# A change to a kernel

A Trainium2 kernel in raw Bass. Each change is traced through the code before it is run; then its result is given, and at the end why.

## The inputs

From the reference program:

~~~python
D_MODEL = 1024
BATCH = 1
SEQ = 512
DEPTH = 2
HEAD_DIM = 64
N_HEADS = D_MODEL // HEAD_DIM
D_FF = 4 * D_MODEL
DECAY_LORA = 64
AAA_LORA = 64
GATE_LORA = 160
N_SHIFT_MIX = 6
BLOCK_Q = 128
N_A_LAYERS = DEPTH // 2
N_B_LAYERS = DEPTH - N_A_LAYERS
NORM_EPS = 1e-6
GN_EPS = 64e-5
DEPTH_2 = 1
N_HEADS_2 = 8
N_KV = 2
GQA = N_HEADS_2 // N_KV
CMP_BLOCK = 32
CMP_STRIDE = 16
SLC_BLOCK = 64
N_SLC = 16
WINDOW = 512
Q_BLOCK = 128
SLC_Q_BLOCK = 64
FORCE_SCORE = 1e4
SCALE = 1.0 / math.sqrt(HEAD_DIM)
CONV_WIDTH = D_MODEL
CONV_K = 3
D_FF_2 = 4 * D_MODEL
EPS = 1e-6
NEG_INF = -1e30
QW = N_HEADS_2 * HEAD_DIM
KVW = N_KV * HEAD_DIM
SPLITS = (QW, KVW, KVW, KVW, KVW, KVW, KVW, 3 * N_HEADS_2,
          CONV_WIDTH, CONV_WIDTH, CONV_WIDTH, D_MODEL, D_MODEL)
PROJ_WIDTH = sum(SPLITS)
SPLIT_POINTS = tuple(int(v) for v in np.cumsum(SPLITS)[:-1])
_drawn_inputs = setup_inputs
def setup_inputs(seed=0):
    out = dict(first_inputs(seed))
    for name, value in second_inputs(seed + 1).items():
        if name != "x":
            out[name + "_2"] = value
    return out
def setup_inputs(seed=0):
    import zlib
    import numpy as np
    out = dict(_drawn_inputs(seed))
    spreads = {}
    factors = {'rwkv_w1': 8.0,
     'rwkv_w2': 8.0,
     'rwkv_a0': 3.702,
     'rwkv_a1': 3.836,
     'rwkv_a2': 3.842,
     'rwkv_k_k': 3.873,
     'rwkv_k_a': 2.891,
     'rwkv_lnx_w': 3.375,
     'rwkv_lnx_b': 8.0,
     'kv_norm_g': 3.979,
     'k_norm_g': 7.141,
     'attn_norm_g': 7.238,
     'q_norm_g': 7.419,
     'q_norm_g_2': 6.502,
     'k_norm_g_2': 7.362,
     'cmp_pos_k_2': 8.0,
     'cmp_pos_v_2': 2.741}
    for name, (base, spread) in spreads.items():
        noise = np.random.default_rng([zlib.crc32(name.encode()), seed]).standard_normal(out[name].shape)
        drawn = base * np.exp(spread * noise) if base else spread * noise
        out[name] = __import__('jax').numpy.asarray(drawn.astype(out[name].dtype))
    for name, factor in factors.items():
        out[name] = (out[name] * factor).astype(out[name].dtype)
    return out
~~~

## The kernel

This version passes the check below. Parts that the changes do not touch are left out, as marked.

~~~python
from contextlib import ExitStack
import numpy as np
import concourse.bass as bass
from concourse import mybir
F32 = mybir.dt.float32
F32R = mybir.dt.float32r
ALU = mybir.AluOpType
ACT = mybir.ActivationFunctionType
AX = mybir.AxisListType.X
BF16 = mybir.dt.bfloat16
P = 128
T = 512
D = 1024
DT = D // P
HD = 64
NH = D // HD
FF = 4 * D
FT = FF // P
DOWNS = FT - 4
QT = T // P
TH = T // 2
C = 64
# ... lines 23 to 39 left out
START = {}
_n = 0
for _name, _c in PHASES:
    START[_name] = _n
# ... lines 44 to 46 left out
RAW = 4
SPL = 2
# ... lines 49 to 90 left out
    first = np.concatenate([c[n].reshape(P, -1) for n, _ in CONSTS], 1).astype(np.float32)
# ... lines 92 to 95 left out
    for row, group in ((HD, 0), (0, 1)):
# ... lines 97 to 107 left out
def build(nc, xT, stream, vecs, consts, consts2, cmpw, out):
# ... lines 109 to 112 left out
    full, tok, sq = [P, DT, T], [P, QT, D], [P, 2, DT, C]
    raw = at("raw", [P, RAW, D], zone(10))
    whi = at("whi", [P, SPL, DT, P], zone(11), F32R)
    wlo = at("wlo", [P, SPL, DT, P], zone(11, 8192), F32R)
# ... lines 117 to 123 left out
    rstd = at("rstd", [P, T], o + 192)
# ... lines 125 to 187 left out
    G = at("G", full, zone(6))
# ... lines 189 to 192 left out
    YH = at("YH", full, zone(1), F32R)
    YL = at("YL", full, zone(2), F32R)
    HH = at("HH", full, zone(4), F32R)
    HL = at("HL", full, zone(5), F32R)
    HQ = at("HQ", full, zone(6), F32R)
    LQ = at("LQ", full, zone(7), F32R)
    hidH = [at(f"hidH{b}", [P, 4, T], zone(6 + b), F32R) for b in range(2)]
    hidL = [at(f"hidL{b}", [P, 4, T], zone(6 + b, 8192), F32R) for b in range(2)]
    relT = at("relT", [P, 2, T], zone(8))
    sqrT = at("sqrT", [P, 2, T], zone(8, 4096))
    FH = at("FH", [P, 7, 4, P], zone(4), F32R)
    FL = at("FL", [P, 7, 4, P], zone(5), F32R)
    zT = [[relT[:, 0, :], relT[:, 1, :]], [at("relA", [P, T], zone(4, 14336))[:, :], at("relB", [P, T], zone(5, 14336))[:, :]]]
    XR = at("XR", full, zone(9))
# ... lines 207 to 211 left out
    KF = at("KF", full, zone(0))
    frow = at("frow", [P, T], zone(9, 8192))
    V2 = at("V2", tok, zone(2))
    QR = at("QR", full, zone(8))
    krow = at("krow", [P, T], zone(9))
    qrow = at("qrow", [P, T], zone(9, 6144))
    OH = at("OH", full, zone(8), F32R)
    OL = at("OL", full, zone(0), F32R)
    CC = at("CC", full, zone(6))
    CU = at("CU", full, zone(7))
    ZH = at("ZH", full, zone(0), F32R)
    ZL = at("ZL", full, zone(1), F32R)
    SG = at("SG", full, zone(8))
    MX = at("MX", full, zone(9))
    R1 = at("R1", full, zone(0))
# ... lines 227 to 241 left out
    MH = at("MH", full, zone(2), F32R)
    ML = at("ML", full, zone(7), F32R)
# ... lines 244 to 256 left out
    def c2(buf, name, i=0):
# ... lines 258 to 260 left out
        return buf["c2"][:, off:off + width]
    def mask(buf, name, i=0):
        return buf["msk"][:, 0:P] if name == "causal" else buf["msk"][:, P + i * CMPB:P + (i + 1) * CMPB]
# ... lines 264 to 284 left out
    with ExitStack() as ctx:
        sems = {}
        shared = {}
        tiles = 0
        for turn, (tag, n) in enumerate([("gn", DT), ("kn2", DT), ("qn2", DT), ("qk", 6)]):
            for what in ("sq", "sum", "spread", "used"):
                shared[f"{tag}_{what}"] = f"heads_{what}", tiles
            shared[f"{tag}_norm"] = "heads_norm", turn
            shared[f"{tag}_root"] = "heads_root", 2 * turn
            tiles += n
# ... lines 295 to 300 left out
        for name, first, value in (("fa_k_hi", "z_new", 40), ("fa_k_b", "z", 40), ("fa_k_lo", "q_new", 52), ("fa_rc", "gram_read", 40),
# ... lines 302 to 307 left out
                                   ("x_scaled", "kk_spread", 8), ("x_sum", "bo_spread", 8), ("x_form_hi", "tok_done", 24), ("x_form_lo", "k_scaled", 8)):
# ... lines 309 to 313 left out
        tiles = 0
        for phase in ("kv_k", "kv_f", "fox_q", "kv_v", "conv_c", "gate_x", "nsa_q", "nsa_kv", "nsa_g", "gate_y"):
            shared[phase] = "tile_read", tiles
            tiles += COUNT[phase]
# ... lines 318 to 320 left out
        def S(name):
            name = shared.get(name, (name, 0))[0]
            if name not in sems:
                sems[name] = ctx.enter_context(nc.semaphore(name))
            return sems[name]
        ps = ctx.enter_context(nc.psum_tensor("ps", [P, 8, T], F32))
# ... lines 327 to 334 left out
        PAIR_AT = [12, 14, 20, 22]
# ... lines 336 to 339 left out
        def pair_raw(m, r, tile, half):
            j = (START[f"mlp{m}"] + PAIR_AT[r] + tile) % RAW
            return raw[:, j, half * T:half * T + T]
# ... lines 343 to 351 left out
        SCALED = [0, 1, 2, 4, 5]
# ... lines 353 to 360 left out
        def _(sp):
            def half_of_x(j):
                sp.dma_start(X[:, 4 * j:4 * j + 4, :], xT[:, 4 * j:4 * j + 4, :]).then_inc(S(f"x_in{j}"), 16)
            def block_of_weights(b):
                sp.dma_start(raw[:, b, :], stream[b]).then_inc(S(f"raw_in{b}"), 16)
# ... lines 366 to 374 left out
            def rest(first, n, i=None):
                for j in range(n):
                    b = first + j if i is None else i * RAW + j
                    sp.wait_ge(S("split_ready"), b - (RAW - 1))
                    src = stream[b] if i is None else stream[bass.ds(b, 1)].squeeze(0)
                    sp.dma_start(raw[:, j, :], src).then_inc(S(f"raw_in{j}"), 16)
            pre = START["rwkv_o"] // RAW
            with sp.Fori(1, pre + 1) as i:
                rest(0, RAW, i)
            sp.wait_ge(S("rec_done"), 1)
            sp.dma_start(X[:, :, :], xT).then_inc(S("x_again"), 16)
            with sp.Fori(pre + 1, NBLK // RAW) as i:
                rest(0, RAW, i)
            rest(NBLK - NBLK % RAW, NBLK % RAW)
# ... lines 389 to 393 left out
        def _(pool):
            def split_hi(b, j, turn):
                s = SLOT.get(b, j % SPL) if isinstance(b, int) else j % SPL
                if isinstance(b, int) and b == START["out"] + 2:
                    pool.wait_ge(S("blk"), START["branch_a"] + 1)
                elif not isinstance(b, int) or b >= 2 * RAW and not 0 <= b - START["rwkv_o"] < 6:
                    pool.wait_ge(S("blk"), b - (SPL - 1))
                elif b - START["rwkv_o"] in range(4):
                    pool.wait_ge(S("rec_done"), 1)
                elif b - START["rwkv_o"] in (4, 5):
                    pool.wait_ge(S("blk"), b - 5)
                elif b in FREED:
                    pool.wait_ge(S("blk"), FREED[b])
                pool.wait_ge(S(f"raw_in{j}"), (turn + 1) * 16)
# ... lines 408 to 410 left out
                hi = whi[:, s, :, :]
                if isinstance(b, int) and b in APART:
                    hi = APART[b][0]
                pool.tensor_scalar(hi, raw[:, j, :].rearrange("p (k m) -> p k m", k=DT), 1.0, 0.0, ALU.mult, ALU.add)\
                    .then_inc(S("hi_ready"), 1)
                pool.wait_ge(S("hi_ready"), b + 1)
            def lo_apart(b, j):
                hi, lo = APART[b]
                pool.tensor_tensor(lo, raw[:, j, :].rearrange("p (k m) -> p k m", k=DT), hi.bitcast(F32), ALU.subtract)\
                    .then_inc(S("split_ready"), 1)
            def split_lo(j, a, z, b=None):
                s = SLOT.get(b, j % SPL)
                return pool.tensor_tensor(wlo[:, s, a:z, :], raw[:, j, a * P:z * P].rearrange("p (k m) -> p k m", k=z - a),
                                          whi[:, s, a:z, :].bitcast(F32), ALU.subtract)
            def split(b, j, turn):
                split_hi(b, j, turn)
                if isinstance(b, int) and b in APART:
                    lo_apart(b, j)
                else:
                    split_lo(j, 0, DT, b if isinstance(b, int) else None).then_inc(S("split_ready"), 1)
            def splits(first, end):
                for b in range(first, min(end, -(-first // RAW) * RAW)):
                    split(b, b % RAW, b // RAW)
                a, z = -(-first // RAW), end // RAW
                if z > a:
                    with pool.Fori(a, z) as i:
                        for j in range(RAW):
                            split(i * RAW + j, j, i)
                for b in range(max(first, max(a, z) * RAW), end):
                    split(b, b % RAW, b // RAW)
            for b in range(START["k"]):
                split(b, b % RAW, b // RAW)
            for b in range(START["k"], START["gate_up"]):
                split_hi(b, b % RAW, b // RAW)
            pool.wait_ge(S("split_ready"), START["gate_up"])
# ... lines 446 to 450 left out
            splits(START["gate_up"], START["rwkv_o"])
            y0 = START["rwkv_o"]
            for b in range(y0, y0 + 4):
                split_hi(b, b % RAW, b // RAW)
            pool.wait_ge(S("split_ready"), y0 + 2)
            lo_apart(y0 + 2, 2)
            lo_apart(y0 + 3, 3)
            for b in range(y0 + 4, y0 + 6):
                split_hi(b, b % RAW, b // RAW)
            pool.wait_ge(S("split_ready"), y0 + 5)
            split_lo(1, 0, DT, y0 + 5).then_inc(S("split_ready"), 1)
            def form_lows(m, i, r):
                for p in range(7):
                    pool.wait_ge(*count("form_hi", 7 * pair_number(m, i, r) + p + 1))
                    low = pool.tensor_tensor(FL[:, p, :, :], form_source(m, r, p), FH[:, p, :, :].bitcast(F32), ALU.subtract)
                    low.then_inc(count("form_lo", 0)[0] if p < 5 else S("split_ready"), 1)
                pool.sem_inc(S("hi_ready"), 2)
            def split_down(m, i, o):
                b = START[f"mlp{m}"] + o + 16 * i
                for j in range(4):
                    slot, turn = (START[f"mlp{m}"] + o + j) % RAW, (START[f"mlp{m}"] + o + j) // RAW + 4 * i
                    pool.wait_ge(S("blk"), b + j - (5 if j < 2 else 1))
                    pool.sem_inc(S("split_turn"), 1)
                    pool.wait_ge(S(f"raw_in{slot}"), (turn + 1) * 16)
                    pool.sem_inc(S("split_turn"), 1)
                    pool.tensor_scalar(whi[:, slot % SPL, :, :], raw[:, slot, :].rearrange("p (k m) -> p k m", k=DT), 1.0, 0.0, ALU.mult, ALU.add)\
                        .then_inc(S("hi_ready"), 1)
                    pool.wait_ge(S("hi_ready"), b + j + 1)
                    split_lo(slot, 0, DT).then_inc(S("split_ready"), 1)
            def mlp_splits(m):
                with pool.Fori(0, 3) as i:
                    form_lows(m, i, 0)
                    form_lows(m, i, 1)
                    split_down(m, i, 16)
# ... lines 485 to 491 stand in the diff
                per_pair = len([x for x in units if x[1] == 0])
                def stack(p, hp, normalised):
                    if new is not None:
                        pool.wait_ge(*count(new, p + 1))
                    if p == 0 and hp == 0:
                        pool.wait_ge(S("split_ready"), last_split)
                    elif p < 2 and normalised == 0:
# ... lines 499 to 531 left out
            def fox_splits(p, v):
                b = START["kv_v"] + 4 + p
                j = b % RAW
                if v == 1:
                    split_hi(b, j, b // RAW)
                elif v == 3:
                    split_lo(j, 0, DT // 2).then_inc(S("lo_half"), 1)
                    pool.wait_ge(S("lo_half"), p + 1)
# ... lines 540 to 546 stand in the diff
            def nsa_splits(p, v):
                n, part, _ = gate_slot(12 * p + v)
                b = GATES + 1 + n
                j = b % RAW
                if part == 0:
                    split_hi(b, j, b // RAW)
                elif part == 1:
                    split_lo(j, 0, DT // 2).then_inc(S("lo_half"), 1)
                elif part == 2:
                    pool.wait_ge(S("lo_half"), 9 + n)
                    split_lo(j, DT // 2, DT).then_inc(S("split_ready"), 1)
            def first_gate():
                pool.wait_ge(*count("na_q_nat", 2))
                split(GATES, GATES % RAW, GATES // RAW)
                pool.wait_ge(S("g3_read"), 1)
            attend("na", NSA, A2, lambda p: R1[:, p, :], GATES, gate_of, beside=nsa_splits, first=first_gate)
            third = START["out"] + 2
# ... lines 564 to 570 stand in the diff
        NMIX = 24
        def mix_of(n):
            return (0, n) if n < DT else (1 + n % 2, (n - DT) // 2)
        def mix_parts(n):
            m, i = mix_of(n)
            if m == 2:
                return mixVH[:, i, :], mixVL[:, i, :]
            return mixH[:, i % 2, :], mixL[:, i % 2, :]
# ... lines 579 to 591 left out
        def _(pe):
            def three(acc, w, hi, lo, start, stop):
                s, k = w
                pe.matmul(acc, whi[:, s, k, :], hi, start=start, stop=False)
                pe.matmul(acc, whi[:, s, k, :], lo, start=False, stop=False)
                return pe.matmul(acc, wlo[:, s, k, :], hi, start=False, stop=stop)
# ... lines 598 to 621 left out
            def lora_up(first, end):
                if first == 0:
                    pe.wait_ge(S("split_ready"), START["lora_up"] + 1)
# ... lines 625 to 639 left out
            for n, b in enumerate(SCALED):
                pe.wait_ge(S("split_ready"), b + 1)
# ... lines 642 to 653 left out
            for p in range(2):
                for i in range(DT):
# ... lines 656 to 658 left out
                    pe.wait_ge(S("split_ready"), b + 1)
                    for t in range(DT):
# ... lines 661 to 665 left out
                        mm = three(ps[:, e, :], (b % SPL, e), *mix_parts(n), i == 0, i == 7)
# ... lines 667 to 671 left out
            def tokens(u):
# ... lines 673 to 677 left out
                elif 0 < u < 8:
                    pe.wait_ge(S("tok_a"), u)
                elif u in (8, 9):
                    pe.wait_ge(S("tok_a"), u - 1)
                elif u in (10, 11):
                    pe.wait_ge(S("kk_used"), DT)
                elif 12 <= u < 20:
                    pe.wait_ge(S("tok_a"), u - 3)
                elif u >= 20 and u % 2 == 0:
                    pe.wait_ge(S("tok_a"), 16 + (u - 20) // 2 + 1)
                elif u >= 20:
# ... lines 689 to 705 left out
            for e in range(DT):
                b = START["v"] + e
                pe.wait_ge(S("split_ready"), b + 1)
                pe.wait_ge(S("rkv_read"), 8 + e + 1 if e < 4 else 16 + e - 3)
                for k in range(DT):
                    mm = three(ps[:, e % 4, :], (b % SPL, k), mixVH[:, k, :], mixVL[:, k, :], k == 0, k == DT - 1)
# ... lines 712 to 892 left out
            def ready(b):
                pe.wait_ge(S("split_ready"), b + 1)
            def linear(phase, hi, lo, lo_sem, read, before, norm=None, between=None):
                start, n = START[phase], COUNT[phase]
                (lo_sem, lo0), (read, read0) = lo_sem, read
                def bank_read(j):
                    for sem, tiles in before:
                        mine = [k + 1 for k in range(tiles) if k % 4 == j]
                        pe.wait_ge(*count(sem, mine[-1] if mine else tiles))
                def tile(b, j, s, e=None, first=False):
# ... lines 903 to 905 left out
                    else:
                        pe.wait_ge(*count(read, read0 + e - 3))
# ... lines 908 to 927 left out
                    steps(0, 6, DT).then_inc(S("blk"), 1)
                    steps(1, 2, DT).then_inc(S("blk"), 1)
# ... lines 930 to 948 left out
            def mlp(m, norm, hi, lo):
                base = START[f"mlp{m}"]
                def up(b, g, first=False, free=True):
# ... lines 952 to 957 left out
                    for j in range(4):
# ... lines 959 to 961 left out
                        if free:
                            pe.wait_ge(S("rel"), 8 * m + g * 4 + j - 3)
# ... lines 964 to 968 left out
                            steps(0, 6, DT).then_inc(S("blk"), 1)
                        else:
                            steps(j, 2 if first and j == 1 else 0, DT).then_inc(S("blk"), 1)
                        if first and j == 1:
                            norm_mean(norm)
                def pair_up(i, r):
                    Q, b = pair_number(m, i, r), pair_block(m, i, r)
                    if r == 0:
                        pe.wait_ge(S("rel"), 8 * m + 8)
                    for p, (bank, start) in enumerate([(0, True), (1, True), (2, True), (3, True), (0, False), (2, False), (3, False)]):
# ... lines 979 to 982 left out
                        else:
                            pe.wait_ge(S("split_ready"), b + p - 4)
# ... lines 985 to 992 left out
                def down(b, g, buf, first=False, last=False):
                    for j in range(4):
                        if j == 0:
                            pe.wait_ge(S("hid"), FT * m + g * 4 + 4)
# ... lines 997 to 1020 left out
            g0, y0 = START["gate_up"], START["rwkv_o"]
# ... lines 1022 to 1106 left out
            def attend(tag, units, B, keys_of, values_of, bias_rows, after, outs, beside=None, second=None):
# ... lines 1108 to 1130 left out
                def turn(u):
                    pe.wait_ge(*count(f"{tag}_pn", u + 1))
                    if u:
                        pe.wait_ge(*count(f"{tag}_pt", u))
                    w = min(P, keys(u))
                    for hp in range(2):
                        if hp:
                            pe.wait_ge(*count(f"{tag}_pnp", u + 1))
                            if u:
                                pe.wait_ge(*count(f"{tag}_ptd", u))
                        for j in range((keys(u) + P - 1) // P):
                            mm = pe.transpose(ps[0:w, 4 + hp, j * P:(j + 1) * P], B["P"][:, 2 * (u % 2) + hp, j * P:j * P + w], ident)
                        mm.then_inc(count(f"{tag}_t", 0)[0], 1)
# ... lines 1144 to 1215 left out
            for j in range(DT // 2):
# ... lines 1217 to 1222 left out
                for o in range(2):
                    for k in range(DT // 2):
                        if j == 0 and o == 0:
                            pe.wait_ge(*count("fa_out_lo", DT // 2 + k + 1))
                        mm = three(ps[:, 4 + 2 * (j % 2) + o, :], (b % SPL, DT // 2 * o + k), OH[:, DT // 2 + k, :], OL[:, DT // 2 + k, :],
# ... lines 1228 to 1255 left out
            def gate_step(g, bank, k):
# ... lines 1257 to 1259 left out
                mm = three(ps[:, bank, :], (b % SPL, k), HH[:, k, :], HL[:, k, :], k == 0, k == DT - 1)
# ... lines 1261 to 1318 left out
            for j in range(4):
# ... lines 1320 to 1322 left out
                wide_tiles(b, b % SPL, j, 0, (NHi, lambda k: NLo[k // 2][:, k % 2, :]), None if j < 2 else ("mixed", 2 * j - 2),
                           count("na_out_lo", 4) if j == 0 else None, "ba_half")
            o0 = START["out"]
            def out_part(e, first, end):
                for k in range(first, end):
                    if e == 0:
                        pe.wait_ge(S("lo_mx"), k + 1)
                    mm = three(ps[:, e % 4, :], ((o0 + e) % SPL, k), MH[:, k, :], ML[:, k, :], k == 0, k == DT - 1)
# ... lines 1331 to 1350 left out
        def _(act):
# ... lines 1352 to 1361 left out
            def norm_squares(n, tag=None, gain=None, g0=0, hi=None):
                for i in range(DT):
# ... lines 1364 to 1371 left out
                    mark(act.activation(tmp[i % 2][:, :], X[:, i, :], ACT.Square), "norm_sq")
            def norm_root(n):
# ... lines 1374 to 1377 left out
                mark(act.activation(rstd[:, :], ps[:, 4, :], ACT.Sqrt, scale=1.0 / D, bias=epsn[:, 0:1]), "norm_root")
            act.wait_ge(S("vec_in"), 16)
            act.wait_ge(S("consts_set"), 1)
            for i in range(DT):
# ... lines 1382 to 1384 left out
                mark(act.activation(tmp[i % 2][:, :], X[:, i, :], ACT.Square), "norm_sq")
# ... lines 1386 to 1402 left out
            def rkv_read(p, e):
                dst = (Kk, Rr)[p]
# ... lines 1405 to 1408 left out
                mark(act.activation(dst[:, e, :], ps[:, e, :], ACT.Copy), "rkv_read")
# ... lines 1410 to 1457 left out
            def kk_square(i):
# ... lines 1459 to 1461 left out
                mark(act.activation(tmp[i % 2][:, :], KN[:, i, :], ACT.Square), "kk_sq")
# ... lines 1463 to 1471 left out
            mark(act.activation(rstd[0:112, :], ps[0:112, 4, :], ACT.Sqrt), "kk_norm")
# ... lines 1473 to 1532 left out
            def head_squares(tag, n, src, after):
                for i in range(n):
                    act.wait_ge(*count(after[0], after[1] + i))
                    if i >= 2:
                        act.wait_ge(*count(f"{tag}_sum", i - 1))
                    mark(act.activation(tmp[i % 2][:, :], src(i), ACT.Square), f"{tag}_sq")
            def head_root(tag, n, bank_, bias, rows=rstd):
                act.wait_ge(*count(f"{tag}_sum", n))
# ... lines 1541 to 1560 stand in the diff
                        act.wait_ge(*count("x_scaled", DT * m + DT))
                        src = XR[:, 0:4, 0:TH] if p == 0 else XR[:, 4:8, TH:T]
                    else:
                        act.wait_ge(*count("x_sum", 5 * m + n))
                        src = BF[p][:, :, :]
                    mark(act.activation(BH[p][:, :, :], src, ACT.Copy), "x_form_hi")
                def form_high(i, r, p):
                    Q, b = pair_number(m, i, r), pair_block(m, i, r)
                    if r == 0:
                        act.wait_ge(S("blk"), base + 8)
# ... lines 1571 to 1593 left out
                def square(i, r, o):
# ... lines 1595 to 1598 left out
                    act.wait_ge(S("hid"), FT * m + g * 4 + j - 1)
                    act.activation(sqrT[:, o, :], zT[r % 2][o], ACT.Square).then_inc(S("full"), 1)
                def hidden_high(i, r, o):
                    g, j = 2 * i + 2 + r // 2, 2 * (r % 2) + o
                    act.wait_ge(S("full"), FT * m + g * 4 + j + 1)
                    act.activation(hidH[r // 2][:, j, :], sqrT[:, o, :], ACT.Copy).then_inc(S("hidhi"), 1)
                def turn_of_pairs(i, r):
# ... lines 1606 to 1619 left out
                    square(i, r, 1)
                    hidden_high(i, r, 0)
                    hidden_high(i, r, 1)
                    first_quarter(i, n)
                    second_quarter(i, n)
                    second_tile(i, n)
                    square(i, n, 0)
# ... lines 1627 to 1641 stand in the diff
            act.wait_ge(S("y_done"), NCH)
            act.sem_inc(S("rec_done"), 1)
            mark(act.activation(sgH[:, :, :], sgF[:, :, :], ACT.Copy), "sg_hi")
            for i in range(DT):
                act.wait_ge(S("gn_c"), i + 1)
                mark(act.activation(bon[:, i, :] if i < 6 else tmp[i - 6][:, :], Rr[:, i, :], ACT.Square), "gn_sq")
            head_root("gn", DT, 5, epsg)
# ... lines 1649 to 1688 left out
            def attend(tag, units, B, src, dst, extras, outs, beside=None, stacked=False):
# ... lines 1690 to 1717 left out
                def output(p):
                    act.wait_ge(*count(f"{tag}_pv", (p + 1) * per_pair))
                    mark(act.activation(dst[:, p, :], ps[:, outs[p % len(outs)], :], ACT.Copy), f"{tag}_out_hi")
# ... lines 1721 to 1795 left out
            mark(act.activation(KS[:, 0, 0:CMPN], KC[:, 0:CMPN], ACT.Square), "kc_sq")
# ... lines 1797 to 1841 left out
        def _(dve):
# ... lines 1843 to 1859 left out
            def norm_recip(n):
                dve.wait_ge(S("norm_root"), n + 1)
                link(dve.reciprocal(rstd[:, :], rstd[:, :]))
# ... lines 1863 to 1869 left out
            def mixed_weights(b):
                j, turn = SCALED[b] % RAW, SCALED[b] // RAW
                dve.wait_ge(S(f"raw_in{j}"), 16 * (turn + 1))
                mu = vec[:, VOFF["mu"]:VOFF["mu"] + 48].rearrange("p (m k) -> p k m", k=DT)
                om = omu[:, :].rearrange("p (m k) -> p k m", k=DT)
                if b < 2:
                    w = raw[:, j, :].rearrange("p (k h m) -> p k h m", k=DT, h=2)
                    mark(dve.tensor_tensor(w, w, (om, mu)[b][:, :, 1:5:3].unsqueeze(3).to_broadcast([P, DT, 2, LORA]), ALU.mult), "mixed_weights")
                elif b < 4:
                    w = raw[:, j, :].rearrange("p (k m) -> p k m", k=DT)
                    mark(dve.tensor_tensor(w, w, (om, mu)[b - 2][:, :, 5:6].to_broadcast([P, DT, P]), ALU.mult), "mixed_weights")
                else:
                    w = raw[:, j, :].rearrange("p (k m) -> p k m", k=DT)
                    link(dve.tensor_tensor(w[:, :, 0:32], w[:, :, 0:32], om[:, :, 5:6].to_broadcast([P, DT, 32]), ALU.mult))
                    mark(dve.tensor_tensor(w[:, :, 32:64], w[:, :, 32:64], mu[:, :, 5:6].to_broadcast([P, DT, 32]), ALU.mult), "mixed_weights")
            def x_lo(i):
                dve.wait_ge(S("x_hi"), i + 1)
                mark(dve.scalar_tensor_tensor(XL[:, i, :], X[:, i, :], vcol("norm_g", i), XH[:, i, :].bitcast(F32), ALU.mult, ALU.subtract), "x_lo")
            link(dve.tensor_scalar(oka[:, :], vec[:, VOFF["k_a"]:VOFF["k_a"] + DT], -1.0, 1.0, ALU.mult, ALU.add))
            mixed_weights(0)
            def normed(i):
                mark(dve.scalar_tensor_tensor(H[:, i, :], X[:, i, :], vcol("norm_g", i), rstd[:, :], ALU.mult, ALU.mult), "h_ready")
# ... lines 1892 to 1901 left out
            for b in range(2):
                dve.wait_ge(S("blk"), b + 1)
                link(dve.tensor_tensor(loF[:, :] if b == 0 else loS[:, 0, :], ps[:, b, :], rstd[:, :], ALU.mult))
# ... lines 1905 to 1908 left out
            mark(dve.tensor_tensor(loL[:, :], loF[:, :], loH[:, :].bitcast(F32), ALU.subtract), "lo_split")
# ... lines 1910 to 1919 left out
            def mix_lo(n):
# ... lines 1921 to 1923 left out
                link(dve.tensor_tensor(lo, mixM[:, n % 2, :], hi.bitcast(F32), ALU.subtract), "mix_lo")
            def low_part(b):
                j, s = b % RAW, b % SPL
                dve.wait_ge(S("hi_ready"), b + 1)
                dve.tensor_tensor(wlo[:, s, :, :], raw[:, j, :].rearrange("p (k m) -> p k m", k=DT),
                                  whi[:, s, :, :].bitcast(F32), ALU.subtract).then_inc(S("split_ready"), 1)
            def gate_lora_a():
                dve.wait_ge(S("blk"), 3)
                link(dve.tensor_tensor(sgF[:, 0, :], ps[:, 2, :], rstd[:, :], ALU.mult))
                dve.wait_ge(S("blk"), 4)
                link(dve.tensor_tensor(loS[:, 1, :], ps[:, 3, :], rstd[:, :], ALU.mult), "g_read")
            def gate_lora_b():
                dve.wait_ge(S("blk"), 5)
                link(dve.tensor_tensor(sgF[0:32, 1, :], ps[0:32, 5, :], rstd[0:32, :], ALU.mult))
                link(dve.tensor_tensor(loS[0:32, 2, :], ps[32:64, 5, :], rstd[32:64, :], ALU.mult), "g_read")
# ... lines 1939 to 1994 left out
            def low_rows(rows, src, name):
                for r in (slice(32, 48), slice(96, 112)):
                    mark(dve.tensor_tensor(rows[r, :], src[r, :], rows[r, :].bitcast(F32), ALU.subtract), name)
            def key_root():
                dve.wait_ge(S("kk_norm"), 1)
                link(dve.tensor_scalar(rstd[0:112, :], rstd[0:112, :], 1e-12, None, ALU.max))
                link(dve.reciprocal(rstd[0:112, :], rstd[0:112, :]))
                link(dve.tensor_copy(kkR[0:112, :], rstd[0:112, :]))
                low_rows(kkR, rstd, "kk_root")
# ... lines 2004 to 2083 left out
            def split_input(i, gain, g0, hi, lo):
                dve.wait_ge(S("normed_hi"), ticks.get("normed_lo", 0) + 1)
                mark(dve.scalar_tensor_tensor(lo[:, i, :], X[:, i, :], vcol(gain, g0 + i), hi[:, i, :].bitcast(F32), ALU.mult, ALU.subtract), "normed_lo")
# ... lines 2087 to 2098 left out
            def scaled(phase, dst, factor=None, only=None):
                for e in range(COUNT[phase]) if only is None else [only]:
                    dve.wait_ge(S("blk"), START[phase] + e + 1)
                    mark(dve.tensor_tensor(dst(e), ps[:, e % 4, :], (rstd if factor is None else factor)[:, :], ALU.mult), phase)
            def head_recip(tag, low, factor=None, rows=rstd):
# ... lines 2104 to 2109 left out
            def mlp(m, norm, after=None):
                base = START[f"mlp{m}"]
                gain = [("mlp_g", 0), ("mlp_g", 8), ("norm2", 0)][m]
                def x_scaled(e):
                    mark(dve.scalar_tensor_tensor(XR[:, e, :], X[:, e, :], vcol(gain[0], gain[1] + e), rstd[:, :], ALU.mult, ALU.mult), "x_scaled")
                XQ = {(a, c): XR[:, 4 * a - 4:4 * a, TH * c - TH:TH * c] for a in (1, 2) for c in (1, 2)}
                def x_sum(p):
                    if p == 1:
                        dve.wait_ge(*count("x_scaled", DT * m + DT))
                    out = BF[p][:, :, :]
                    if p == 1:
                        ins = dve.tensor_tensor(out, XQ[1, 1], XQ[2, 2], ALU.add)
                    elif p == 2:
                        ins = dve.scalar_tensor_tensor(out, XQ[1, 1], -1.0, XQ[1, 2], ALU.mult, ALU.subtract)
                    elif p == 4:
                        ins = dve.tensor_tensor(out, XQ[2, 1], XQ[1, 1], ALU.subtract)
                    elif p == 5:
                        ins = dve.tensor_tensor(out, XQ[1, 2], XQ[2, 2], ALU.subtract)
                    else:
                        ins = dve.scalar_tensor_tensor(out, XQ[2, 1], -1.0, XQ[2, 2], ALU.mult, ALU.subtract)
                    mark(ins, "x_sum")
                def x_form_low(p):
                    src = XQ[1, 1] if p == 0 else XQ[2, 2] if p == 3 else BF[p][:, :, :]
                    dve.wait_ge(*count("x_form_hi", 7 * m + p + 1))
                    mark(dve.tensor_tensor(BL[p][:, :, :], src, BH[p][:, :, :].bitcast(F32), ALU.subtract), "x_form_lo")
                def form_sum(i, r, n):
                    Q, b = pair_number(m, i, r), pair_block(m, i, r)
                    j, turn = (base + PAIR_AT[r] + (n > 0)) % RAW, (base + PAIR_AT[r] + (n > 0)) // RAW + 4 * i
                    if n < 2:
                        dve.wait_ge(S(f"raw_in{j}"), (turn + 1) * 16)
                    if n == 0:
                        dve.wait_ge(S("split_ready"), b - 6)
# ... lines 2142 to 2147 left out
                def difference(i, r):
# ... lines 2149 to 2151 left out
                    dve.tensor_tensor(V, ps[:, 1, 0:TH], M2, ALU.subtract).then_inc(count("chain", 0)[0], 1)
# ... lines 2153 to 2157 left out
                def fourth_quarter(i, r):
# ... lines 2159 to 2161 left out
                    dve.wait_ge(S("full"), FT * m + 4 * (2 * i + 2 + r // 2))
                    dve.tensor_tensor(zT[r % 2][1][:, TH:T], ps[:, 3, 0:TH], VT, ALU.subtract).then_inc(count("chain", 0)[0], 1)
# ... lines 2164 to 2166 left out
                def third_quarter(i, r):
                    dve.wait_ge(S("blk"), pair_block(m, i, r) + 2)
                    dve.tensor_tensor(zT[r % 2][1][:, 0:TH], V, ps[:, 3, 0:TH], ALU.subtract).then_inc(count("chain", 0)[0], 1)
                def hidden_low(i, r, o):
                    g, j = 2 * i + 2 + r // 2, 2 * (r % 2) + o
                    dve.wait_ge(S("hidhi"), FT * m + g * 4 + j + 1)
                    dve.tensor_tensor(hidL[r // 2][:, j, :], sqrT[:, o, :], hidH[r // 2][:, j, :].bitcast(F32), ALU.subtract).then_inc(S("hid"), 1)
                def group_of_pairs(i, r):
# ... lines 2175 to 2181 left out
                    form_sum(i, n, 3)
                    second_quarter(i, r)
                    third_quarter(i, r)
                    difference(i, n)
                    hidden_low(i, r, 0)
                    difference_and_third(i, n)
                    hidden_low(i, r, 1)
# ... lines 2189 to 2211 stand in the diff
                        for o in range(2):
                            e = 2 * j + o
                            ins = dve.tensor_tensor(X[:, e, :], X[:, e, :], ps[:, 4 + 2 * (j % 2) + o, :], ALU.add)
                            if last:
                                mark(ins, "x_up")
                            elif o:
                                ins.then_inc(S("down"), 1)
                        if last and norm < 5:
                            split_input(2 * j, *after)
# ... lines 2221 to 2234 stand in the diff
                    for n in range(4):
                        form_sum(i, 0, n)
                    add(base + 8 + i * 16, tiles=[2, 3])
                    group_of_pairs(i, 0)
                    add(base + 16 + i * 16, tiles=[0])
                    hidden_low(i, 1, 0)
                    hidden_low(i, 1, 1)
                    add(base + 16 + i * 16, tiles=[1])
                    for n in range(4):
                        form_sum(i, 2, n)
                    add(base + 16 + i * 16, tiles=[2, 3])
                    group_of_pairs(i, 2)
                    add(base + 24 + i * 16, tiles=[0])
                    hidden_low(i, 3, 0)
                    hidden_low(i, 3, 1)
                    add(base + 24 + i * 16, tiles=[1])
                add(base + 56, tiles=[2, 3])
                add(base + 60, last=True)
            dve.wait_ge(S("sg_hi"), 1)
            mark(dve.tensor_tensor(sgL[:, :, :], sgF[:, :, :], sgH[:, :, :].bitcast(F32), ALU.subtract), "sg_split")
# ... lines 2255 to 2257 left out
            def out_low(b, hi, lo):
                dve.wait_ge(S("hi_ready"), b + 1)
                dve.tensor_tensor(lo, raw[:, b % RAW, :].rearrange("p (k m) -> p k m", k=DT), hi.bitcast(F32), ALU.subtract)\
                    .then_inc(S("split_ready"), 1)
            y0 = START["rwkv_o"]
            for e in range(2):
                out_low(y0 + e, *APART[y0 + e])
# ... lines 2265 to 2267 left out
            for n in range(DT + 2):
# ... lines 2269 to 2272 left out
                if 0 <= i:
                    dve.wait_ge(S("y_hi"), i + 1)
                    mark(dve.tensor_tensor(YL[:, i, :], tmp[i % 2][:, :], YH[:, i, :].bitcast(F32), ALU.subtract), "y_lo")
# ... lines 2276 to 2283 left out
            dve.wait_ge(S("split_ready"), y0 + 4)
            out_low(y0 + 4, whi[:, 0, :, :], wlo[:, 0, :, :])
# ... lines 2286 to 2297 left out
            def values_scaled(e, bank):
# ... lines 2299 to 2301 left out
                mark(dve.tensor_tensor(tmp[e % 2][:, :], ps[:, bank, :], rstd[:, :], ALU.mult), "kv_v")
            for e in range(DT):
                scaled("fox_q", lambda e: QR[:, e, :], only=e)
                if e == 1:
                    dve.wait_ge(S("f_log"), 1)
                    link(dve.scalar_tensor_tensor(frow[0:16, :], ssq[0:16, :], 0.0, frow[0:16, :], ALU.min, ALU.subtract))
# ... lines 2308 to 2321 left out
            mark(dve.tensor_tensor(fbiasR[:, 1, :], fbias[:, :], fbiasR[:, 0, :].bitcast(F32), ALU.subtract), "f_bias_lo")
            values_scaled(0, 0)
            def first_stack(hp):
                h = data(hp)
                dve.wait_ge(*count("fa_k_hi", hp + 1))
                mark(dve.tensor_tensor(KSA[across(hp), 0, hp, :], KF[h, 0, :], KSA[h, 0, hp, :].bitcast(F32), ALU.subtract), "fa_k_lo")
                dve.wait_ge(*count("fa_q_nat", hp + 1))
                mark(dve.tensor_tensor(AF["QB"][h, 0, hp, :], QR[h, 0, :], AF["QA"][h, 0, hp, :].bitcast(F32), ALU.subtract), "fa_q_lo")
# ... lines 2330 to 2339 left out
            def attend(tag, units, B, src, dst, lo, outs, gate=None, fox_keys=None, beside=None, stacked=False):
# ... lines 2341 to 2344 left out
                def queries(p, heads=(0, 1)):
                    for hp in heads:
                        h = data(hp)
                        if fox_keys is not None:
                            dve.wait_ge(*count("fa_k_hi", 2 * p + hp + 1))
                            mark(dve.tensor_tensor(KSA[across(hp), p % 2, hp, :], fox_keys(p)[h, :], KSA[h, p % 2, hp, :].bitcast(F32), ALU.subtract), "fa_k_lo")
                        dve.wait_ge(*count(f"{tag}_q_nat", 2 * p + hp + 1))
                        mark(dve.tensor_tensor(B["QB"][h, p % 2, hp, :], src(p)[h, :], B["QA"][h, p % 2, hp, :].bitcast(F32), ALU.subtract), f"{tag}_q_lo")
# ... lines 2353 to 2380 left out
                def output(p):
                    dve.wait_ge(*count(f"{tag}_out_hi", p + 1))
                    mark(dve.tensor_tensor(lo(p), ps[:, outs[p % len(outs)], :], dst[:, p, :].bitcast(F32), ALU.subtract), f"{tag}_out_lo")
# ... lines 2384 to 2411 left out
            def fox_added(e, bank):
                if e % 2:
                    dve.wait_ge(S("blk"), START["fox_o"] + e // 2 + 1)
# ... lines 2415 to 2422 left out
            for j in range(DT // 2):
                dve.wait_ge(S("blk"), START["fox_o"] + DT // 2 + j + 1)
# ... lines 2425 to 2434 left out
            link(dve.tensor_tensor(ssq[:, :], rstd[:, :], rstd[:, :], ALU.mult))
            scaled("conv_c", lambda e: CC[:, e, :], ssq)
            def taps(e):
# ... lines 2438 to 2440 left out
                link(dve.tensor_tensor(CC[:, e, :], CC[:, e, :], rstd[:, :], ALU.mult))
# ... lines 2442 to 2447 left out
            for e in range(DT):
# ... lines 2449 to 2453 left out
                mark(dve.tensor_tensor(ZL[:, e, :], tmp[e % 2][:, :], ZH[:, e, :].bitcast(F32), ALU.subtract), "z_lo")
# ... lines 2455 to 2467 left out
            def gate_scaled(g, bank):
# ... lines 2469 to 2472 left out
                mark(dve.tensor_tensor(SG[:, g % DT, :], ps[:, bank, :], rstd[:, :], ALU.mult), name)
# ... lines 2474 to 2500 left out
            for hp in range(2):
                dve.wait_ge(S("kc_hi"), hp + 1)
                mark(dve.tensor_tensor(KCA[across(hp), hp, :], KC[data(hp), :], KCA[data(hp), hp, :].bitcast(F32), ALU.subtract), "kc_done")
            for i in range(2):
                for hp in range(2):
                    dve.wait_ge(S("k2_hi"), 2 * i + hp + 1)
                    mark(dve.tensor_tensor(K2A[across(hp), i, hp, :], tmp[i][data(hp), :], K2A[data(hp), i, hp, :].bitcast(F32), ALU.subtract), "k2_lo")
# ... lines 2508 to 2513 left out
            for hp in range(2):
                h = data(hp)
                dve.wait_ge(*count("na_q_nat", hp + 1))
                mark(dve.tensor_tensor(A2["QB"][h, 0, hp, :], R1[h, 0, :], A2["QA"][h, 0, hp, :].bitcast(F32), ALU.subtract), "na_q_lo")
# ... lines 2518 to 2526 left out
            for j in range(4):
                for o in range(2):
# ... lines 2529 to 2537 left out
                    mark(dve.scalar_tensor_tensor(ML[:, e, :], MX[:, e, :], 0.5, MH[:, e, :].bitcast(F32), ALU.mult, ALU.subtract), "lo_mx")
            third = START["out"] + 2
            dve.wait_ge(S("hi_ready"), third + 1)
            dve.tensor_tensor(woL[:, :, :], raw[:, third % RAW, :].rearrange("p (k m) -> p k m", k=DT), woH[:, :, :].bitcast(F32), ALU.subtract)\
                .then_inc(S("split_ready"), 1)
# ... lines 2543 to 2594 left out
    first, second = constants()
# ... lines 2596 to 2606 left out
~~~

## The check

Each version is built for the chip and then run in the instruction-level simulator with its race detector on. The run must end, and the outputs must be finite and agree with the reference within bounds. A version can fail by a data race, a semaphore race, a deadlock, NaN or inf, wrong values, a read of memory that it has not written, or a refusal by the build. The simulator fills memory that was never written with NaN and refuses most reads of bytes that still belong to an earlier tile.

## Change 1, to the kernel above

~~~diff
--- before.py
+++ after.py
@@ -485,7 +485,7 @@
                     form_lows(m, i, 2)
                     form_lows(m, i, 3)
                     split_down(m, i, 24)
-            splits(y0 + 6, START["mlp0"] + 12)
+            splits(y0 + 6, START["mlp0"] + 4)
             mlp_splits(0)
             splits(START["mlp0"] + 60, START["kv_v"] + 4)
             def attend(tag, units, B, src, last_split, gate=None, keys=None, beside=None, first=None, new=None):
@@ -540,7 +540,7 @@
                     split_lo(j, DT // 2, DT).then_inc(S("split_ready"), 1)
             attend("fa", FOX, AF, lambda p: QR[:, p, :], START["kv_v"] + 4, keys=lambda p: KF[:, p, :], beside=fox_splits, new="qn2_used")
             GATES = START["gate_y"] + BEFORE_PAIRS - 2
-            splits(START["fox_o"] + 4, START["mlp1"] + 12)
+            splits(START["fox_o"] + 4, START["mlp1"] + 4)
             mlp_splits(1)
             splits(START["mlp1"] + 60, GATES)
             pool.wait_ge(*count("qk_used", 4))
@@ -564,7 +564,7 @@
             splits(START["branch_a"] + 1, third)
             split_hi(third, third % RAW, third // RAW)
             pool.wait_ge(S("split_ready"), third + 1)
-            splits(third + 1, START["mlp2"] + 12)
+            splits(third + 1, START["mlp2"] + 4)
             mlp_splits(2)
             splits(START["mlp2"] + 60, NBLK)
         MIXES = [2, 0, 3]
@@ -1541,20 +1541,53 @@
                 mark(act.activation(rows[0:112, :], ps[0:112, bank_, :], ACT.Sqrt, scale=1.0 / HD, bias=bias[0:112, 0:1]), f"{tag}_norm")
             def mlp(m, norm):
                 base = START[f"mlp{m}"]
-                def group(b, g, first=False):
-                    for j in range(5):
-                        if g == 1:
-                            for p in ((), (0, 1), (2,), (3, 4), (5,))[j]:
-                                x_form_high(p)
-                        if j < 4:
-                            act.wait_ge(S("rel"), 8 * m + g * 4 + j + 1)
-                            if not (first and j < 2):
-                                act.wait_ge(S("hid"), FT * m + g * 4 + j - 1)
-                            act.activation(sqrT[:, j % 2, :], relT[:, j % 2, :], ACT.Square).then_inc(S("full"), 1)
-                        if j:
-                            act.wait_ge(S("full"), FT * m + g * 4 + j)
-                            dst = hid_of(g)
-                            act.activation(dst[:, j - 1, :], sqrT[:, (j - 1) % 2, :], ACT.Copy).then_inc(S("hidhi"), 1)
+                def weight_high(o):
+                    b = base + o
+                    act.wait_ge(S("split_ready"), b)
+                    act.wait_ge(S("blk"), b - (SPL - 1))
+                    act.wait_ge(S(f"raw_in{b % RAW}"), (b // RAW + 1) * 16)
+                    act.activation(whi[:, b % SPL, :, :], raw[:, b % RAW, :].rearrange("p (k m) -> p k m", k=DT), ACT.Copy).then_inc(S("hi_ready"), 1)
+                def squared(g, j):
+                    act.wait_ge(S("rel"), 8 * m + g * 4 + j + 1)
+                    if g or j >= 2:
+                        act.wait_ge(S("hid"), FT * m + g * 4 + j - 1)
+                    act.activation(sqrT[:, j % 2, :], relT[:, j % 2, :], ACT.Square).then_inc(S("full"), 1)
+                def square_high(g, j):
+                    act.wait_ge(S("full"), FT * m + g * 4 + j + 1)
+                    act.activation(hidH[g][:, j, :], sqrT[:, j % 2, :], ACT.Copy).then_inc(S("hidhi"), 1)
+                def first_group():
+                    weight_high(4)
+                    squared(0, 0)
+                    squared(0, 1)
+                    square_high(0, 0)
+                    squared(0, 2)
+                    square_high(0, 1)
+                    weight_high(5)
+                    squared(0, 3)
+                    square_high(0, 2)
+                    square_high(0, 3)
+                def second_group():
+                    weight_high(6)
+                    squared(1, 0)
+                    weight_high(7)
+                    squared(1, 1)
+                    square_high(1, 0)
+                    x_form_high(0)
+                    x_form_high(1)
+                    weight_high(8)
+                    squared(1, 2)
+                    square_high(1, 1)
+                    x_form_high(2)
+                    x_form_high(3)
+                    weight_high(9)
+                    squared(1, 3)
+                    square_high(1, 2)
+                    x_form_high(4)
+                    square_high(1, 3)
+                    x_form_high(5)
+                    x_form_high(6)
+                    weight_high(10)
+                    weight_high(11)
                 def x_form_high(p):
                     n = (0, 1, 3, None, 2, 4, 5)[p]
                     if p in (0, 3):
@@ -1627,15 +1660,8 @@
                     square(i, n, 1)
                     hidden_high(i, n, 0)
                     hidden_high(i, n, 1)
-                parity = [0]
-                def hid_of(g):
-                    return hidH[parity[0]]
-                def turn(b, g, buf, first=False):
-                    parity[0] = buf
-                    group(b, g, first)
-                turn(base, 0, 0, first=True)
-                turn(base + 4, 1, 1)
-                x_form_high(6)
+                first_group()
+                second_group()
                 with act.Fori(0, 3) as i:
                     turn_of_pairs(i, 0)
                     turn_of_pairs(i, 2)
@@ -2189,23 +2215,58 @@
                     fourth_quarter(i, n)
                     second_quarter(i, n)
                     third_quarter(i, n)
-                def squares(b, g, buf, first=False):
-                    for j in range(5):
-                        if g == 1:
-                            for job, p in (((x_sum, 1), (x_sum, 4)), ((x_sum, 2),), ((x_form_low, 0),), ((x_sum, 5),), ((x_sum, 6),))[j]:
-                                job(p)
-                        elif j:
-                            x_scaled(2 * j - 2)
-                            x_scaled(2 * j - 1)
-                        if j < 4:
-                            dve.wait_ge(S("blk"), b + j + 1)
-                            if not (first and j < 2):
-                                dve.wait_ge(S("full"), FT * m + g * 4 + j - 1)
-                            dve.scalar_tensor_tensor(relT[:, j % 2, :], ps[:, j, :], 0.0, rstd[:, :], ALU.max, ALU.mult).then_inc(S("rel"), 1)
-                        if j:
-                            dve.wait_ge(S("hidhi"), FT * m + g * 4 + j)
-                            dve.tensor_tensor(hidL[buf][:, j - 1, :], sqrT[:, (j - 1) % 2, :], hidH[buf][:, j - 1, :].bitcast(F32),
-                                              ALU.subtract).then_inc(S("hid"), 1)
+                def weight_low(o):
+                    b = base + o
+                    dve.wait_ge(S("hi_ready"), b + 1)
+                    dve.tensor_tensor(wlo[:, b % SPL, :, :], raw[:, b % RAW, :].rearrange("p (k m) -> p k m", k=DT), whi[:, b % SPL, :, :].bitcast(F32),
+                                      ALU.subtract).then_inc(S("split_ready"), 1)
+                def read(g, j):
+                    dve.wait_ge(S("blk"), base + 4 * g + j + 1)
+                    if g or j >= 2:
+                        dve.wait_ge(S("full"), FT * m + g * 4 + j - 1)
+                    dve.scalar_tensor_tensor(relT[:, j % 2, :], ps[:, j, :], 0.0, rstd[:, :], ALU.max, ALU.mult).then_inc(S("rel"), 1)
+                def square_low(g, j):
+                    dve.wait_ge(S("hidhi"), FT * m + g * 4 + j + 1)
+                    dve.tensor_tensor(hidL[g][:, j, :], sqrT[:, j % 2, :], hidH[g][:, j, :].bitcast(F32), ALU.subtract).then_inc(S("hid"), 1)
+                def first_group():
+                    read(0, 0)
+                    read(0, 1)
+                    weight_low(4)
+                    read(0, 2)
+                    square_low(0, 0)
+                    x_scaled(0)
+                    x_scaled(1)
+                    square_low(0, 1)
+                    read(0, 3)
+                    weight_low(5)
+                    x_scaled(2)
+                    x_scaled(3)
+                    square_low(0, 2)
+                    x_scaled(4)
+                    x_scaled(5)
+                    square_low(0, 3)
+                def second_group():
+                    read(1, 0)
+                    weight_low(6)
+                    x_scaled(6)
+                    x_scaled(7)
+                    x_sum(1)
+                    read(1, 1)
+                    weight_low(7)
+                    x_sum(4)
+                    square_low(1, 0)
+                    x_sum(2)
+                    read(1, 2)
+                    weight_low(8)
+                    x_form_low(0)
+                    square_low(1, 1)
+                    x_sum(5)
+                    read(1, 3)
+                    weight_low(9)
+                    x_sum(6)
+                    square_low(1, 2)
+                    x_form_low(1)
+                    square_low(1, 3)
                 def add(b, last=False, tiles=range(4)):
                     for j in tiles:
                         dve.wait_ge(S("blk"), b + j + 1)
@@ -2221,14 +2282,15 @@
                             split_input(2 * j + 1, *after)
                             norm_sum(norm + 1, 2 * j)
                             norm_sum(norm + 1, 2 * j + 1)
-                squares(base, 0, 0, first=True)
-                squares(base + 4, 1, 1)
-                x_form_low(1)
+                first_group()
+                second_group()
+                add(base + 8, tiles=[0])
+                weight_low(10)
                 x_form_low(2)
-                add(base + 8, tiles=[0])
                 x_form_low(3)
+                add(base + 8, tiles=[1])
+                weight_low(11)
                 x_form_low(4)
-                add(base + 8, tiles=[1])
                 x_form_low(5)
                 x_form_low(6)
                 with dve.Fori(0, 3) as i:
~~~

### Trace

Step 1, the hunks in order.
- Pool: three `splits(...)` calls end at `mlp{m}`+4 instead of +12 (m = 0, 1, 2), so Pool no longer touches `whi`, `wlo`, `hi_ready` or `split_ready` for blocks base+4..base+11.
- ACT: `group` gives way to `weight_high(o)` (`raw` to `whi`, `hi_ready`+1), `squared`, `square_high` and two fixed groups. `hid_of` and `turn` go. Offsets 4..11 get a `weight_high`.
- DVE: `squares` gives way to `weight_low(o)` (`wlo`, `split_ready`+1), `read`, `square_low` and two groups. `x_scaled`, `x_sum` and `x_form_low` move.
- DVE tail: `weight_low(10)` and `weight_low(11)` are interleaved with `add(base + 8)` tiles 0 and 1.

Step 2, slot, turn and legality. Pool used `j % SPL` with j = b % 4; the new code uses `b % SPL`, which is equal because 4 is a multiple of 2. The `raw_in` target `(b // RAW + 1) * 16` equals `(turn + 1) * 16`. `APART` entries named in the printed lines are y0 blocks and `out`+2, not mlp blocks. Operands are SBUF, `[P, 8, 128]`, with an F32R output, the kind of copy that `hidH` already receives on ACT. Both engines may read and write SBUF.

Step 3, does ACT overwrite a live `whi` slot? Block base+4 takes the slot of base+2. `act.wait_ge(S("blk"), b - (SPL - 1))` is blk ≥ base+3, so PE has finished base+2. Pool's low part of base+2 read that slot too; `split_ready` ≥ base+4 covers it. `wlo` is written after `hi_ready` ≥ b+1, which inherits the same waits. The same holds for base+11, with blk ≥ base+10 and `split_ready` ≥ base+11.

Step 4, are `raw` reads closed before SP refills? SP waits `split_ready` ≥ b-3 before loading b. Loading base+8 into the slot of base+4 needs base+5, reached only by `weight_low(4)`, itself after `weight_high(4)`. The next `raw_in` increment therefore follows ACT's wait on that semaphore.

Step 5, can increments from two engines meet one wait? Pool's last `hi_ready` increment (value base+4) precedes its low part, which brings `split_ready` to base+4. ACT waits for that before its first increment. DVE's first `split_ready` increment follows `hi_ready` base+5. Each later pair alternates the same way.
At the far end Pool enters `form_lows(m, 0, 0)` early and stops at `form_hi`. ACT issues `form_high` after `weight_high(11)`; the ACT queue is strict FIFO, as the Trainium skill's PSUM page states. Could Pool's p = 5 increment of `split_ready` pass `weight_low(11)`? The forms that are sums come from DVE's `form_sum`, placed after `weight_low(11)`, while PE's p = 5 wait `b + p - 4` expects exactly the next number. The body of `form_high` is left out, but a high copy of a sum must follow that sum. Pool also takes p = 0..4 first. `sem_inc(S("hi_ready"), 2)` comes after all seven waits, so after DVE's wait on base+12 as well.

Step 6, circular waits in the first group (values relative to base, FT*m and 8m).
- Of the splits, PE blocks 0..3 need only Pool's, so blk reaches 4 without the new groups.
- ACT `weight_high(4)` needs split 4 and blk 3: met.
- DVE does `read(0,0)`, `read(0,1)`, then `weight_low(4)` at hi 5: met.
- `read(0,2)` needs full 1 from `squared(0,0)` at rel 1.
- ACT's `square_high(0,0)` gives hidhi 1, DVE's `square_low(0,0)` gives hid 1, and `squared(0,2)` needs rel 3 and hid 1: met.
- `weight_high(5)` needs split 5 and blk 4: met. DVE's `square_low(0,1)` needs hidhi 2, issued before `weight_high(5)`; `read(0,3)` needs full 2.
- `squared(0,3)` needs rel 4 and hid 2, both earlier in DVE order. `square_low(0,2)` and `square_low(0,3)` follow it.

Step 7, second group.
- PE block 4: split 5, rel 1, giving blk 5. `weight_high(6)`: split 6, blk 5. `read(1,0)`: blk 5, full 3. `squared(1,0)`: rel 5, hid 3.
- `weight_high(7)`: split 7 from `weight_low(6)`, blk 6 from block 5 (split 6, rel 2). DVE's `x_sum(1)` and `read(1,1)` need nothing later.
- `square_low(1,0)` needs hidhi 5, after `squared(1,1)` at rel 6, hid 4: both earlier.
- `weight_high(8)`: split 8, blk 7. `x_form_high(1)` needs one x_sum, already issued. `squared(1,2)`: rel 7, hid 5; `read(1,2)` follows `square_low(1,0)`, and all of it needs only `square_high(1,0)`.
- `weight_high(9)`: split 9 from `weight_low(8)`, blk 8 from block 7 (split 8, rel 4). `read(1,3)`: full 6, blk 8. `squared(1,3)`: rel 8, hid 6 from `square_low(1,1)` at hidhi 6: met.
- `square_low(1,3)` needs hidhi 8, after `x_form_high(4)` whose sum (second) exists.
- `weight_high(10)`: split 10, blk 9, from down block 8, which needs hid 4 and split 9. DVE tile 0 needs blk 9, then `weight_low(10)` needs hi 11. Tile 1 needs blk 10 (split 10); `weight_high(11)` needs split 11 and blk 10; `weight_low(11)` closes. No cycle appears. PE's omitted down lines may wait on `down`, which tile 0 increments before tile 2 matters.

Step 8, do moved jobs break counted order? x_sum order is 1, 4, 2, 5, 6, matching `(0, 1, 3, None, 2, 4, 5)`. x_form_high runs 0..6 and x_form_low 0..6, as their counts require. x_scaled runs 0..7 before `x_sum(1)`, which waits for all eight. `BF`, `BH` and `BL` placement is left out; relative to `read` most jobs moved later. `x_form_low(1)` now precedes `square_low(1,3)` but still follows `read(1,3)`, hence blk 8, and `hidH[1]`/`sqrT` stay live through the loop, so overlap there is implausible.

Step 9, reuse of `relT`, `sqrT` and `hid`. The conditions `g or j >= 2` equal the old `not (first and j < 2)`, since first was true only for g = 0. Buffers `hidH[g]` and `hidL[g]` equal the old parity 0 and 1.

Step 10, the handoff back. `split_down(m, 0, 16)` waits blk base+11 for j = 0, so block base+10 is done with slot base%2, after DVE's read of `whi`. `FL` writes still follow `form_hi`, behind `blk` ≥ base+8. `splits` with a shorter end handles ranges by the same ceil and floor arithmetic; y0+6..mlp0+3 has no gap. `split_turn` has no printed waiter; lines 408 to 410 are left out.

Step 11, weighing. No fault was found on printed lines. The riskiest new access is ACT writing `whi` while two other engines share the counters; `act.wait_ge(S("split_ready"), b)` with the `blk` wait closes it. Residual risk lies in unseen aliasing and in the handoff at base+12. The forecast is that the version should pass.

Verdict before the run: it passes the check (chance of passing: 84 in 100).

### Result

The version passed the check. It also gave the right result on a Trainium2 chip.

## Why change 1 passed

A near version failed with a semaphore race:

~~~text
SemaphoreRace: Activation (I-15159) increments semaphore 116:hi_ready from 44 to 45 and is not ordered after Pool (I-588)'s wait for it >= 44, which can be met by Pool (I-586) (incremented it to 44) and also by this update: on hardware the wait may pass after either.
~~~

From that version to this one:

~~~diff
--- before.py
+++ after.py
@@ -1544,4 +1544,5 @@
                 def weight_high(o):
                     b = base + o
+                    act.wait_ge(S("split_ready"), b)
                     act.wait_ge(S("blk"), b - (SPL - 1))
                     act.wait_ge(S(f"raw_in{b % RAW}"), (b // RAW + 1) * 16)
~~~

The weakest point is the handoff of `hi_ready` from Pool to ACT at base+4. For its last block, base+3, Pool increments `hi_ready` to base+4, waits in `pool.wait_ge(S("hi_ready"), b + 1)`, then reads `whi` for the low part, which raises `split_ready` to base+4. ACT's first `weight_high(4)` raises `hi_ready` too. `act.wait_ge(S("split_ready"), b)`, with b = base+4, puts that increment after Pool's low part, hence after Pool's wait.

The near version lacks only this line. Its remaining wait, `blk` ≥ base+3, shows that PE finished base+2, so only `split_ready` ≥ base+3; `raw_in` orders ACT against the load. Its message names ACT raising 44 to 45 against Pool's wait for 44, which fits base = 40 and blocks 43 and 44. The rule behind the message: a wait must not be open to an update that can also meet it and that is ordered neither after the wait nor after the increments that the wait counted. An early ACT increment could then let Pool read `whi` before its own write has landed; on a chip this is not run.

For later blocks the same line orders ACT after `weight_low` of the block before, which itself waits for `hi_ready` at b + 1. In the code before the change Pool raised both counters for these blocks, in its own order.

The trace in hindsight. Step 5 decided it: Pool's increment to base+4 precedes its low part, "ACT waits for that before its first increment", and ACT and DVE then alternate. It did not spell out that the wait at risk is Pool's own for base+4. Steps 6 and 7 recount correctly, up to `weight_high(11)` at split 11 and blk 10. Step 5 on the bodies of `form_high` and `form_sum`, step 7 on the omitted down lines, step 8 on the placement of `BF`, `BH` and `BL`, and step 10 on `split_turn` rested on left-out lines. The pass settles for the simulator that these bring no race or deadlock it detects; the chip run separately gave the right result.

To carry over. When part of a counted hi/low split moves to another engine, check that the new engine's first increment is ordered after the old engine's last wait on that same semaphore, or after the increments that this wait counted, not merely after the slot's last matmul reader.
